# A change to a kernel

A Trainium2 kernel in Tile. Each change is traced through the code before it is run; then its result is given, and at the end why.

## The inputs

From the reference program:

~~~python
D_MODEL = 1024
BATCH = 1
SEQ = 2048
DEPTH = 1
GRID_W = 64
CTX_LEN = 256
N_MOD = 6
H_ATTN = 8
KV_ATTN = 2
HD_ATTN = 64
GQA_GROUP = H_ATTN // KV_ATTN
ATTN_WIDTH = H_ATTN * HD_ATTN
KV_WIDTH = KV_ATTN * HD_ATTN
ROPE_THETA = 10000.0
ROPE_PAIRS_AXIS = HD_ATTN // 4
Q_BLOCK = 128
H_GDN = 4
DK_GDN = 128
DV_GDN = 128
GDN_QK = H_GDN * DK_GDN
GDN_QKV_WIDTH = H_GDN * (2 * DK_GDN + DV_GDN)
GDN_WIDTH = H_GDN * DV_GDN
GDN_CHUNK = 64
SHORT_CONV = 3
MIX_WIDTH = ATTN_WIDTH + GDN_WIDTH
IN_SPLITS = (ATTN_WIDTH, KV_WIDTH, KV_WIDTH, GDN_QKV_WIDTH, GDN_WIDTH, H_GDN, H_GDN, H_GDN, H_GDN)
IN_WIDTH = ATTN_WIDTH + 2 * KV_WIDTH + GDN_QKV_WIDTH + GDN_WIDTH + 4 * H_GDN
D_FF = 2816
FFN_CONV = 3
EPS = 1e-6
kernel_name = "hymba_style_attn_gdn_dit_block"
_drawn_inputs = setup_inputs
def setup_inputs(seed: int = 0) -> dict:
    key = jax.random.key(seed)
    ks = jax.random.split(key, 24)
    f32 = jnp.float32
    L = DEPTH
    def normal(k, shape, scale):
        return scale * jax.random.normal(k, shape, f32)
    def gain(k, shape):
        return 1.0 + 0.05 * jax.random.normal(k, shape, f32)
    a_log = jnp.log(jax.random.uniform(ks[12], (2, L, H_GDN), f32, 1.0, 16.0))
    dt = jnp.exp(jax.random.uniform(ks[13], (2, L, H_GDN), f32, float(np.log(1e-3)), float(np.log(1e-1))))
    dt_bias = dt + jnp.log(-jnp.expm1(-dt))
    return {
        "x": normal(ks[0], (BATCH, SEQ, D_MODEL), 1.0),
        "c": normal(ks[1], (BATCH, D_MODEL), 1.0),
        "ctx": normal(ks[2], (BATCH, CTX_LEN, D_MODEL), 1.0),
        "c_ctx": normal(ks[3], (D_MODEL,), 1.0),
        "w_mod": normal(ks[4], (L, D_MODEL, N_MOD * D_MODEL), 0.5 * D_MODEL ** -0.5),
        "b_mod": normal(ks[5], (L, N_MOD * D_MODEL), 0.02),
        "norm1_g": gain(ks[6], (L, D_MODEL)),
        "w_in": normal(ks[7], (L, D_MODEL, IN_WIDTH), D_MODEL ** -0.5),
        "q_norm_g": gain(ks[8], (L, HD_ATTN)),
        "k_norm_g": gain(ks[9], (L, HD_ATTN)),
        "attn_out_g": gain(ks[10], (L, ATTN_WIDTH)),
        "conv_qkv_w": normal(ks[11], (L, SHORT_CONV, GDN_QKV_WIDTH), SHORT_CONV ** -0.5),
        "a_log_f": a_log[0],
        "a_log_b": a_log[1],
        "dt_bias_f": dt_bias[0],
        "dt_bias_b": dt_bias[1],
        "gdn_norm_g": gain(ks[14], (L, DV_GDN)),
        "w_out": normal(ks[15], (L, MIX_WIDTH, D_MODEL), MIX_WIDTH ** -0.5),
        "norm2_g": gain(ks[16], (L, D_MODEL)),
        "w_up": normal(ks[17], (L, D_MODEL, 2 * D_FF), D_MODEL ** -0.5),
        "ffn_conv_w": normal(ks[18], (L, FFN_CONV, 2 * D_FF), FFN_CONV ** -0.5),
        "ffn_conv_b": normal(ks[19], (L, 2 * D_FF), 0.02),
        "w_down": normal(ks[20], (L, D_FF, D_MODEL), D_FF ** -0.5),
        "final_norm_g": gain(ks[21], (D_MODEL,)),
    }
def setup_inputs(seed=0):
    import zlib
    import numpy as np
    out = dict(_drawn_inputs(seed))
    spreads = {}
    factors = {'ctx': 5.204,
     'norm1_g': 4.635,
     'q_norm_g': 8.0,
     'k_norm_g': 8.0,
     'attn_out_g': 25.66,
     'a_log_f': 3.335,
     'gdn_norm_g': 7.881,
     'norm2_g': 3.79,
     'ffn_conv_b': 8.0}
    for name, (base, spread) in spreads.items():
        noise = np.random.default_rng([zlib.crc32(name.encode()), seed]).standard_normal(out[name].shape)
        drawn = base * np.exp(spread * noise) if base else spread * noise
        out[name] = jnp.asarray(drawn.astype(out[name].dtype))
    for name, factor in factors.items():
        out[name] = (out[name] * factor).astype(out[name].dtype)
    return out
~~~

## The kernel

This version passes the check below. Parts that the changes do not touch are left out, as marked.

~~~python
import re
from contextlib import ExitStack, contextmanager
import numpy as np
import concourse.bass as bass
import concourse.tile as tile
from concourse import mybir
from concourse._compat import with_exitstack
F32 = mybir.dt.float32
F32R = mybir.dt.float32r
F16 = mybir.dt.float16
BF16 = mybir.dt.bfloat16
AF = mybir.ActivationFunctionType
ALU = mybir.AluOpType
AX = mybir.AxisListType.X
PSUM = bass.MemoryType.PSUM
DRAM = bass.MemoryType.DRAM
P = 128
D = 1024
KT = D // P
T = 2048
TC = 256
NCH = T // 512
NTT = T // P
NCC = TC // P
NCK = NCC + NTT
HD = 64
HA = 8
KV = 2
HG = 4
NG = 12
DFF = 2816
NJ = DFF // P
EPS = 1e-6
BIG = 1e30
DW = 1.1
PSHIFT = 8.317766166719343
VTOP = 1024.0
YB, UB = 3, 3
RINGS = dict(s=2, o=2, g=4, p=4, hp=2, lp=2, ht=1, lt=1, q=2, h=4, fa=1, at=1, fb=2, tT=1, tk=1, st=2, t=2, fin=1)
EXPS = ((0, 8), (8, NCK))
XB, LATER, KVW, DTB = 13, 2, 10.0, 5
SQG, ADDG, LOG = (), (3, 5, 7), (1, 4, 6)
HI, LO = 6, 17
C_C, C_CC, C_BM, C_N1, C_N2, C_FN, C_CQ, C_FC, C_FB = 0, 8, 16, 64, 72, 80, 88, 124, 256
C_END = 300
R_Q, R_K, R_AO, R_GN, R_AL, R_DT, R_END = 0, 64, 128, 640, 768, 776, 784
K_ID, K_ONE, K_TLF, K_TLB, K_OFF, K_OFB, K_SUF, K_SUB, K_SEL = 0, 128, 256, 384, 512, 640, 768, 896, 1024
K_LV = 1088
K_END = K_LV + 128 + 2 * 6 * 64
B_ID, B_MSF, B_MSB, B_MIF, B_MIB, B_ER = 0, 128, 256, 384, 512, 640
B_END = 768
# ... lines 52 to 55 left out
    parts = [
        r == c,
        np.ones((P, P)),
        (r <= c) & half,
        (r >= c) & half,
        (r < 64) & (c >= 64),
# ... lines 62 to 93 left out
def view_shape(pattern, shape, sizes):
    left, right = (re.findall(r"\([^)]*\)|\S+", s) for s in pattern.split("->"))
    dims = dict(sizes)
    for tok, n in zip(left, shape):
        names = tok.strip("()").split()
        free = [x for x in names if x not in dims]
        known = int(np.prod([dims[x] for x in names if x in dims]))
        for x in free:
            dims[x] = n // known
    return [int(np.prod([dims[x] for x in tok.strip("()").split()])) for tok in right]
class Lazy:
    def __init__(self, root, shape, dtype, box=None, steps=()):
        self.root, self.shape, self.dtype, self.steps = root, list(shape), dtype, steps
        self.direct = box is None
        self.box = box or [(0, n) for n in shape]
    def _next(self, shape, step, dtype=None, box=None):
        return Lazy(self.root, shape, dtype or self.dtype, box or self.box, self.steps + (step,))
    def __getitem__(self, idx):
        idx = idx if isinstance(idx, tuple) else (idx,)
        shape, box = [], []
        for d, n in enumerate(self.shape):
            i = idx[d] if d < len(idx) else slice(None)
            a, b, _ = i.indices(n) if isinstance(i, slice) else (i, i + 1, 1)
            box.append((a, b))
            if isinstance(i, slice):
                shape.append(b - a)
        return self._next(shape, lambda x: x[idx], box=box if self.direct else None)
    def rearrange(self, pattern, **sizes):
        return self._next(view_shape(pattern, self.shape, sizes), lambda x: x.rearrange(pattern, **sizes))
    def unsqueeze(self, i):
        return self._next(self.shape[:i] + [1] + self.shape[i:], lambda x: x.unsqueeze(i))
    def broadcast_to(self, shape):
        return self._next(shape, lambda x: x.broadcast_to(shape))
    def bitcast(self, dtype):
        return self._next(self.shape, lambda x: x.bitcast(dtype), dtype=dtype)
    def get(self):
        x = self.root.real()
        for s in self.steps:
            x = s(x)
        return x
class Ring:
    def __init__(self, bufs):
        self.free, self.made, self.given = [0.0] * bufs, {}, {}
class Root:
    def __init__(self, name, make, ring, tile_=None, psum=False):
        self.name, self.psum = name, psum
        self.make, self.ring, self.tile = make, ring, tile_
        self.writers, self.readers, self.ops, self.stays = [], [], set(), 0
    def real(self):
        if self.tile is None:
            self.tile = self.make()
        return self.tile
class Planned:
    def __init__(self, eng):
        self.eng, self.calls, self.dur, self.move, self.turns = eng, [], 0.0, 0.0, False
        self.deps, self.behind, self.allocs = set(), set(), []
class PlanEngine:
    def __init__(self, plan, key, engine):
        self.plan, self.key, self.engine = plan, key, engine
    def __getattr__(self, name):
        return lambda **kw: self.plan.add(self.key, getattr(self.engine, name), name, kw)
class Plan:
    LAG = dict(PE=200.0, S=250.0, V=170.0, G=170.0, SY=60.0)
    TILE = 14.0
    ISSUED, SEEN = 1275.0, 930.0
    OWN = dict(PE=0.0, S=60.0, V=60.0, G=60.0, SY=0.0)
    def __init__(self, tc, *psum):
        self.tc, self.psum, self.ops, self.rings, self.open = tc, psum, [], {}, None
        self.track, self.spent, self.gate = None, {}, None
        nc = tc.nc
        for key, e in (("PE", nc.tensor), ("V", nc.vector), ("S", nc.scalar), ("G", nc.gpsimd), ("SY", nc.sync)):
            setattr(self, key, PlanEngine(self, key, e))
    def tile(self, pool, shape, dtype, tag, name, bufs):
        ring = self.rings.setdefault((id(pool), tag), Ring(bufs))
        root = Root(name, lambda: pool.tile(shape, dtype, tag=tag, name=name, bufs=bufs), ring, psum=any(pool is x for x in self.psum))
        return Lazy(root, shape, dtype)
    def wrap(self, tile_, shape, dtype):
        return Lazy(Root(None, None, None, tile_), shape, dtype)
    @staticmethod
    def keep(tiles):
        for t in tiles:
            t.root.stays = 1
    @contextmanager
    def group(self):
        self.open = []
        yield
        self.open = None
    @staticmethod
    def cost(eng, name, kw):
        def src(x):
            return isinstance(x, Lazy) and x.root.psum
# ... lines 185 to 226 left out
            def hit(es):
                for o, b in es:
                    if o != i and all(p < q2 and p2 < q for (p, q), (p2, q2) in zip(b, v.box)):
                        op.deps.add(o)
# ... lines 231 to 253 left out
    def order(self, weights):
# ... lines 255 to 262 left out
        def lag(a, b):
            return 0.0 if a.move else self.OWN[a.eng] if a.eng == b.eng else self.LAG[a.eng]
# ... lines 265 to 278 left out
        free = dict.fromkeys(self.LAG, 0.0)
# ... lines 280 to 294 left out
        for _ in range(n):
# ... lines 296 to 338 left out
            for s in succ[i] + issued[i]:
                left[s] -= 1
                if not left[s]:
                    pool[ops[s].eng].append(s)
        return sorted(range(n), key=lambda i: (start[i], i)), start, end
    def issue(self, weights):
        order, start, end = self.order(weights)
        with self.tc.manual_schedule():
            for i in order:
                for fn, kw in self.ops[i].calls:
                    fn(**{k: v.get() if isinstance(v, Lazy) else v for k, v in kw.items()})
class Direct:
    def __init__(self, nc):
        self.PE, self.V, self.S, self.G, self.SY = nc.tensor, nc.vector, nc.scalar, nc.gpsimd, nc.sync
    def tile(self, pool, shape, dtype, tag, name, bufs):
        return pool.tile(shape, dtype, tag=tag, name=name, bufs=bufs)
    @contextmanager
    def group(self):
        yield
@with_exitstack
def kernel_body(
    ctx: ExitStack,
    tc: tile.TileContext,
    xt, ct, cols_d, rows_d, k32_d, kb_d, rope_d,
    wm1, wm2, wig, wiq, wiz, wikv, wo, wu, wd,
    out, probe=None, upto=9,
):
    nc = tc.nc
    V, S, G, PE, SY = nc.vector, nc.scalar, nc.gpsimd, nc.tensor, nc.sync
    const = ctx.enter_context(tc.tile_pool(name="const", bufs=1))
    dram = ctx.enter_context(tc.tile_pool(name="dram", bufs=1, space=DRAM))
    gsc = dram.tile([NCK, P, 6, 512], F32, name="gsc")
    qsc = dram.tile([NTT, P, HA, P], F32, name="qsc")
    ksc = dram.tile([NCK, P, KV, P], F32, name="ksc")
    vsc = dram.tile([NCK, P, 128], F32, name="vsc")
    zsc = dram.tile([NTT, P, 512], F32, name="zsc")
    osc = dram.tile([NTT, P, 512], F32, name="osc")
    osm = dram.tile([NTT, P, 512], F32, name="osm")
    oat = dram.tile([NTT, P, 512], F32, name="oat")
    x1c = dram.tile([P, KT, T + 2], F32, name="x1c")
    h2c = dram.tile([NCH, P, KT, 512], F32, name="h2c")
    hcd = dram.tile([P, 2, KT, TC], F32, name="hcd")
    rsc = dram.tile([2, NCK, HG, 12, 3, P], BF16, name="rsc")
    cols = const.tile([P, C_END], F32, name="cols")
    SY.dma_start(out=cols, in_=cols_d)
    k32 = const.tile([P, K_TLF], F32, name="k32")
    SY.dma_start(out=k32, in_=k32_d[:, 0:K_TLF])
    ident = k32[:, K_ID:K_ID + P]
    ones = k32[:, K_ONE:K_ONE + P]
    mhalf = const.tile([P, 1], F32, name="mhalf")
    G.memset(mhalf, -0.5)
    mod2 = const.tile([P, 32], F32, name="mod2")
    aff2 = const.tile([P, 8], F32, name="aff2")
    p12 = ExitStack()
    c1 = p12.enter_context(tc.tile_pool(name="c1", bufs=1, side="right"))
    kdec = c1.tile([P, NCK, 8], F32, name="kdec")
    kbe = c1.tile([P, NCK, 8], F32, name="kbe")
    beta = c1.tile([P, NCK, 8], F32, name="beta")
    dlast = c1.tile([P, NCK, 8], F32, name="dlast")
    def rsqrt_pool(out, in_, n, scale, G=G):
        sh = list(out.shape)
        G.tensor_scalar(out=out, in0=in_, scalar1=scale, scalar2=EPS, op0=ALU.mult, op1=ALU.add)
        G.tensor_tensor(out=out, in0=out, in1=mhalf.broadcast_to(sh), op=ALU.pow)
    def rep_rstd(e, ps_pool, ps_tag, ps_bufs, rs_pool, rs_bufs, ps, w, tag):
        n, m = (w + P - 1) // P, min(P, w)
        rc = e.tile(rs_pool, [P, 2 * n], F32, "nrc", f"nrc_{tag}", rs_bufs)
        e.V.tensor_scalar(out=rc[:m], in0=ps[:m, :2 * n], scalar1=1.0 / D, scalar2=EPS, op0=ALU.mult, op1=ALU.add)
        e.G.tensor_tensor(out=rc[:m], in0=rc[:m], in1=mhalf[:m].broadcast_to([m, 2 * n]), op=ALU.pow)
        rs = e.tile(ps_pool, [P, 512], F32, ps_tag, f"nrs_{tag}", ps_bufs)
        dg = e.tile(rs_pool, [P, n, m], F32, "ndg", f"ndg_{tag}", rs_bufs)
        for i in range(n):
            e.V.tensor_scalar(out=dg[:m, i, :], in0=ident[:m, :m], scalar1=rc[:m, 2 * i:2 * i + 1], scalar2=None,
                              op0=ALU.mult)
        e.PE.matmul(out=rs[:, :w], lhsT=ones[:m, :], rhs=dg[:m].rearrange("p a b -> p (a b)"), start=True, stop=True)
        return rs[:, :w]
    def norm_stats(sq_pool, ps_pool, rs_pool, x, w, tag):
        acc = sq_pool.tile([P, w], F32, tag="nacc", name=f"nacc_{tag}")
        for k in range(KT):
            if k == 0:
                S.activation(out=acc, in_=x[:, k, :], func=AF.Square)
            else:
                sq = sq_pool.tile([P, w], F32, tag="nsq", name=f"nsq_{tag}_{k}", bufs=2)
                S.activation(out=sq, in_=x[:, k, :], func=AF.Square)
                V.tensor_tensor(out=acc, in0=acc, in1=sq, op=ALU.add)
        ps = ps_pool.tile([P, 512], F32, tag="nps", name=f"nps_{tag}")
        for i, a in enumerate(range(0, w, P)):
            b = min(a + P, w)
            PE.matmul(out=ps[:b - a, 2 * i:2 * i + 2], lhsT=acc[:, a:b], rhs=ones[:, 0:2], start=True, stop=True)
        return rep_rstd(Direct(nc), ps_pool, "nps", 1, rs_pool, 2, ps, w, tag)
    def prods(ps, hi_l, lo_l, hi_r, lo_r, n, first=True, last=True):
        for k in range(n):
            st = first and k == 0
            en = last and k == n - 1
            PE.matmul(out=ps, lhsT=hi_l(k), rhs=hi_r(k), start=st, stop=False)
            PE.matmul(out=ps, lhsT=hi_l(k), rhs=lo_r(k), start=False, stop=False)
            PE.matmul(out=ps, lhsT=lo_l(k), rhs=hi_r(k), start=False, stop=en)
    def split_ring(pool, src, kt, nm, bufs=3):
        raw = pool.tile([P, 8, P], F32, tag="raw", name=f"raw_{nm}", bufs=2)
        SY.dma_start(out=raw[:, :kt], in_=src)
        ws = pool.tile([P, 2, 8, P], F32R, tag="ws", name=f"ws_{nm}", bufs=bufs)
        S.copy(out=ws[:, 0, :kt], in_=raw[:, :kt])
        G.tensor_tensor(out=ws[:, 1, :kt], in0=raw[:, :kt], in1=ws[:, 0, :kt].bitcast(F32), op=ALU.subtract)
        return ws
    p1 = ExitStack()
    hpool = p1.enter_context(tc.tile_pool(name="hpool", bufs=1, reuse_waits="tile"))
    ps1 = p1.enter_context(tc.tile_pool(name="ps1", bufs=3, space=PSUM, reuse_waits="tile"))
    pst = p1.enter_context(tc.tile_pool(name="pst", bufs=2, space=PSUM, reuse_waits="tile"))
    psn = p1.enter_context(tc.tile_pool(name="psn", bufs=1, space=PSUM, reuse_waits="tile"))
    pq = ExitStack()
    xp = pq.enter_context(tc.tile_pool(name="xp", bufs=XB, side="right", reuse_waits="tile"))
    np_ = pq.enter_context(tc.tile_pool(name="np", bufs=1, side="right", reuse_waits="tile"))
    def load_w(e, src, nm_):
        ws = []
        for k in range(KT):
            if k % 2 == 0:
                raw = e.tile(xp, [P, 2, 256], F32, "x", f"raw_{nm_}{k}", XB)
                e.SY.dma_start(out=raw, in_=src[:, k:k + 2, :])
            w = e.tile(xp, [P, 2, 256], F32R, "x", f"ws_{nm_}{k}", XB)
            e.S.copy(out=w[:, 0, :], in_=raw[:, k % 2, :])
            e.V.tensor_tensor(out=w[:, 1, :], in0=raw[:, k % 2, :], in1=w[:, 0, :].bitcast(F32), op=ALU.subtract)
            ws.append(w)
        return ws
    def tokproj(e, h, ws, n, nm_):
        ps = e.tile(ps1, [P, 512], F32, "pp", f"pq_{nm_}", 3)
        for k in range(KT):
            with e.group():
                e.PE.matmul(out=ps[:, :n], lhsT=h(0, k), rhs=ws[k][:, 0, :], start=k == 0, stop=False)
                e.PE.matmul(out=ps[:, :n], lhsT=h(0, k), rhs=ws[k][:, 1, :], start=False, stop=False)
                e.PE.matmul(out=ps[:, :n], lhsT=h(1, k), rhs=ws[k][:, 0, :], start=False, stop=k == KT - 1)
        return ps
    later = []
    def run_later(keep):
        while len(later) > keep:
            later.pop(0)()
    def rope_table(e, wk, rows, nm, c, ro, sc):
        t12 = e.tile(wk, [P, 4, 2, 64], F32, "t12", f"t12{nm}{c}", 3)
        e.SY.dma_start(out=t12, in_=rope_d[:, 4 * c:4 * c + 4])
# ... lines 476 to 486 left out
    def headnorm(e, wk, ps, nh, nm_):
        pv = ps.rearrange("p (h d) -> p h d", d=HD)
        sq = e.tile(wk, [P, 4, HD], F32, "sq", f"hsq_{nm_}", 1)[:, :nh, :]
        e.S.activation(out=sq, in_=pv, func=AF.Square)
        ss = e.tile(wk, [P, 4], F32, "ss", f"hss_{nm_}", 3)[:, :nh]
        e.V.tensor_reduce(out=ss, in_=sq, axis=AX, op=ALU.add)
        rsqrt_pool(ss, ss, nh, 1.0 / HD, G=e.G)
        y = e.tile(wk, [P, 4, HD], F32, "hn", f"hn_{nm_}", 2)[:, :nh, :]
        e.V.tensor_tensor(out=y, in0=pv, in1=ss.unsqueeze(2).broadcast_to([P, nh, HD]), op=ALU.mult)
        return y
    def rope(e, wk, y, nh, i, t12, nm_):
        b = e.tile(wk, [P, 4, HD], F32, "rb", f"rb_{nm_}", 1)[:, :nh, :]
        for hf in range(2):
            o = slice(32 * hf, 32 * hf + 32)
            oo = slice(32 - 32 * hf, 64 - 32 * hf)
            e.G.tensor_tensor(out=b[:, :, o], in0=y[:, :, oo],
                            in1=t12[:, i, 1, o].unsqueeze(1).broadcast_to([P, nh, 32]), op=ALU.mult)
        a = e.tile(wk, [P, 4, HD], F32, "ra", f"ra_{nm_}", 2)[:, :nh, :]
        e.V.tensor_tensor(out=a, in0=y, in1=t12[:, i, 0, :].unsqueeze(1).broadcast_to([P, nh, HD]), op=ALU.mult)
        e.V.tensor_tensor(out=a, in0=a, in1=b, op=ALU.add)
        return a
    def put(e, wk, a, nh, nm_, dst):
        st = e.tile(wk, [P, 4, 2, HD], F32R, "st", f"st_{nm_}", 3)[:, :nh]
        e.S.copy(out=st[:, :, 0, :], in_=a)
        e.V.tensor_tensor(out=st[:, :, 1, :], in0=a, in1=st[:, :, 0, :].bitcast(F32), op=ALU.subtract)
        def fin():
            pt = e.tile(pst, [P, 512], F32, "pt", f"pt_{nm_}", 2)
            with e.group():
                for h in range(nh):
                    e.PE.transpose(out=pt[:, h * P:(h + 1) * P],
                                 in_=st[:, h].rearrange("p a b -> p (a b)").bitcast(F32), identity=ident)
            qt = e.tile(wk, [P, 4, P], F32, "qt", f"qt_{nm_}", 2)[:, :nh]
            e.S.copy(out=qt, in_=pt[:, :nh * P].rearrange("p (h t) -> p h t", t=P))
            e.SY.dma_start(out=dst, in_=qt)
        later.append(fin)
        run_later(LATER)
    def front(plan, wk):
        V, S, G, PE, SY = plan.V, plan.S, plan.G, plan.PE, plan.SY
        mk = plan.tile
        def once(pool, shape, dtype, name):
            return mk(pool, shape, dtype, name, name, 1)
        def place(i, f, dtype, name):
            return mk(hpool, [P, KT, 512], dtype, f"h{i}{f}", name, 1)
# ... lines 530 to 552 left out
        def stats(i, x):
# ... lines 554 to 567 left out
            return rep_rstd(plan, pst, "pb", 2, np_, 1, ps, w, f"a{i}")
        def affine(i, x, rs, hi, lo, k):
            b = 1 if i < 0 else 0
            hf = hi.bitcast(F32)
            V.scalar_tensor_tensor(out=x, in0=x, scalar=aff1[:, k, b:b + 1], in1=rs, op0=ALU.mult, op1=ALU.mult)
            S.activation(out=hi, in_=x, func=AF.Identity, bias=mod1[:, k, b:b + 1])
            if k in LOG:
                G.tensor_scalar(out=x, in0=x, scalar1=mod1[:, k, b:b + 1], scalar2=None, op0=ALU.add)
                G.tensor_tensor(out=lo, in0=x, in1=hf, op=ALU.subtract)
            else:
                V.scalar_tensor_tensor(out=lo, in0=x, scalar=mod1[:, k, b:b + 1], in1=hf, op0=ALU.add,
                                       op1=ALU.subtract)
# ... lines 580 to 601 left out
        rs = stats(0, x)
        V.tensor_tensor(out=mod1, in0=mps[:, 0:32].rearrange("p (a b) -> p a b", b=2),
                        in1=cols[:, C_BM:C_BM + 16].unsqueeze(2).broadcast_to([P, 16, 2]), op=ALU.add)
        V.tensor_scalar(out=aff1, in0=mod1[:, 8:16, :], scalar1=1.0, scalar2=None, op0=ALU.add)
        V.tensor_tensor(out=aff1, in0=aff1, in1=cols[:, C_N1:C_N1 + 8].unsqueeze(2).broadcast_to([P, 8, 2]),
                        op=ALU.mult)
        plan.gate = last
        plan.track = "w"
        SY.dma_start(out=rows, in_=rows_d.partition_broadcast(P))
# ... lines 611 to 637 left out
        def of_chunk(tt):
            i, sl = tt // 4, slice((tt % 4) * P, (tt % 4 + 1) * P)
            return lambda f, k: hl[i][f][:, k, sl]
# ... lines 641 to 651 left out
        rs = stats(-1, x)
# ... lines 653 to 669 left out
    with tc.tile_pool(name="wk", bufs=2, reuse_waits="tile") as wk:
        hl, ab, rows, sil, ws = front(Plan(tc, ps1, pst, psn), wk)
        direct = Direct(nc)
        def of_chunk(tt):
            sl = slice((tt % 4) * P, (tt % 4 + 1) * P)
            return lambda f, k: hl[tt // 4][f][:, k, sl]
# ... lines 676 to 686 left out
    def decay_setup():
        pb = ExitStack()
        bp = pb.enter_context(tc.tile_pool(name="bp", bufs=1, side="right", reuse_waits="tile"))
        bparts = {}
        with tc.tile_pool(name="dp", bufs=1, side="right", reuse_waits="tile") as dp:
            tri = dp.tile([P, K_SEL - K_TLF], F32, name="tri")
            SY.dma_start(out=tri, in_=k32_d[:, K_TLF:K_SEL])
            def tm(k):
                return tri[:, k - K_TLF:k - K_TLF + P]
            x = dp.tile([P, NCK, 16], F32, name="spx")
# ... lines 697 to 699 left out
            e = dp.tile([P, NCK, 16], F32, name="spe")
# ... lines 701 to 703 left out
            s_ = dp.tile([P, NCK, 16], F32, name="sps")
# ... lines 705 to 707 left out
            s2 = dp.tile([P, NCK, 16], F32, name="sps2")
# ... lines 709 to 715 left out
            na = dp.tile([P, 8], F32, name="na")
            S.activation(out=na, in_=rows[:, R_AL:R_AL + 8], func=AF.Exp)
            g = dp.tile([P, NCK, 8], F32, name="g")
            V.scalar_tensor_tensor(out=g, in0=x[:, :, 0:8], scalar=-1.0,
                                   in1=na.unsqueeze(1).broadcast_to([P, NCK, 8]), op0=ALU.mult, op1=ALU.mult)
            lnb = dp.tile([P, NCK, 8], F32, name="lnb")
# ... lines 722 to 724 left out
            sums = dp.tile([P, 3, NCK, 8], F32, name="sums")
            for a, (kf, kbk) in enumerate(((K_OFF, K_OFB), (K_TLF, K_TLB), (K_SUF, K_SUB))):
                ps = pst.tile([P, 512], F32, tag="pb", name=f"dsum{a}")
# ... lines 728 to 733 left out
            ps = pst.tile([P, 512], F32, tag="pb", name="dtot")
# ... lines 735 to 737 left out
            gbl = dp.tile([P, NCK, 8], F32, name="gbl")
# ... lines 739 to 742 left out
            for nm, src in (("off", sums[:, 0]), ("loc", sums[:, 1]), ("gbl", gbl)):
                r = dp.tile([P, NCK, 8], F32, tag="rest", name=f"rest_{nm}")
                cur = src
                for j in range(3):
                    b = bp.tile([P, 2, NCK, 4], BF16, name=f"bp_{nm}{j}")
# ... lines 748 to 754 left out
        with tc.tile_pool(name="dr", bufs=1, side="right", reuse_waits="tile") as dp:
            b16 = dp.tile([P, P], BF16, name="b16")
            V.tensor_copy(out=b16, in_=ident)
            for d in range(2):
                rt = dp.tile([n4, 12, 3, P], BF16, tag="rt", name=f"rt{d}")
                G.memset(rt, 1.0)
                for nm, sets in (("off", ((0, 0, 1.0), (1, 1, -1.0), (2, 0, 1.0))),
                                 ("loc", ((1, 1, -1.0), (2, 0, 1.0))), ("gbl", ((0, 0, 1.0),))):
                    for j in range(3):
                        pt = pst.tile([P, 1024], BF16, tag="pb", name=f"rtp{d}{nm}{j}")
# ... lines 765 to 774 left out
    rp = rpx.enter_context(tc.tile_pool(name="rp", bufs=1, reuse_waits="tile"))
    def load_g(blk):
        ws = rp.tile([P, 2, KT, P], F32R, tag="ws", name=f"ws_g{blk}", bufs=2)
        for kh in range(2):
            raw = rp.tile([P, 4, P], F32, tag="raw", name=f"raw_g{blk}_{kh}", bufs=3)
            SY.dma_start(out=raw, in_=wig[blk, :, 4 * kh:4 * kh + 4, :])
            S.copy(out=ws[:, 0, 4 * kh:4 * kh + 4], in_=raw)
            G.tensor_tensor(out=ws[:, 1, 4 * kh:4 * kh + 4], in0=raw, in1=ws[:, 0, 4 * kh:4 * kh + 4].bitcast(F32),
                            op=ALU.subtract)
        return ws
    with tc.tile_pool(name="zp", bufs=2, reuse_waits="tile") as zp_:
        for hf in range(2):
            for tt in range(NTT):
# ... lines 788 to 793 left out
                zt = zp_.tile([P, 256], F32, tag="zt", name=f"zt_{n_}")
# ... lines 795 to 802 left out
    with ExitStack() as pg:
        hcp = pg.enter_context(tc.tile_pool(name="hcp", bufs=1, side="right", reuse_waits="tile"))
        hc = hcp.tile([P, 2, KT, TC], F32R, name="hc")
        up = pg.enter_context(tc.tile_pool(name="up", bufs=1, reuse_waits="tile"))
        tp = pg.enter_context(tc.tile_pool(name="tp", bufs=2, reuse_waits="tile"))
        def tokens_front(blk, y, ck0, nt, nm):
# ... lines 809 to 811 left out
            pt = pst.tile([P, 512], F32, tag="pt", name=f"pt_{nm}")
# ... lines 813 to 815 left out
            def scaled(engines, src, sc, slot):
                for d, eng in enumerate(engines):
                    kd = tp.tile([P, 4, P], F32, tag="dt", name=f"kd_{nm}_{d}", bufs=DTB)
                    if eng is S:
                        for i in range(nt):
                            S.activation(out=kd[:, i, :], in_=src[:, i, :], func=AF.Copy,
                                         scale=sc[:, ck0 + i, 4 * d + h:4 * d + h + 1])
                    else:
                        eng.tensor_tensor(out=kd[:, :nt], in0=src, in1=sc[:, ck0:ck0 + nt, 4 * d + h].unsqueeze(2)
                                          .broadcast_to([P, nt, P]), op=ALU.mult)
                    SY.dma_start(out=gsc[ck0:ck0 + nt, :, slot + 2 * d, hs].rearrange("c p f -> p c f"), in_=kd[:, :nt])
# ... lines 827 to 829 left out
            tk = tp.tile([P, 4, P], F32, tag="tk", name=f"tk_{nm}")
            sq = tp.tile([P, 4, P], F32, tag="sq", name=f"sq_{nm}", bufs=1)
            S.activation(out=sq[:, :nt], in_=pv, func=AF.Square)
            ss = tp.tile([P, 4], F32, tag="ss", name=f"ss_{nm}")
# ... lines 834 to 842 left out
            def back():
                pb = pst.tile([P, 512], F32, tag="pb", name=f"pb_{nm}")
                for i in range(nt):
                    PE.transpose(out=pb[:, i * P:(i + 1) * P], in_=tk[:, i, :], identity=ident)
                dt_ = tp.tile([P, 4, P], F32, tag="dt", name=f"dt_{nm}", bufs=DTB)
                S.copy(out=dt_[:, :nt], in_=pb[:, :w].rearrange("p (a b) -> p a b", b=P))
                SY.dma_start(out=gsc[ck0:ck0 + nt, :, 0 if kind == 1 else 5, hs].rearrange("c p f -> p c f"),
                             in_=dt_[:, :nt])
            return back
        mps2 = psn.tile([P, 512], F32, tag="nps", name="mps2")
        def mod_piece(cb):
            parts = []
            for kh in range(2):
                w = rp.tile([P, 4, P], F32, tag="raw", name=f"wm2_{cb}_{kh}", bufs=3)
                SY.dma_start(out=w, in_=wm2[cb, :, 4 * kh:4 * kh + 4, :])
                G.tensor_tensor(out=w, in0=w, in1=sil[:, 4 * kh:4 * kh + 4, 0:1].broadcast_to([P, 4, P]), op=ALU.mult)
                acc = tp.tile([P, P], F32, tag="wacc", name=f"wacc_{cb}_{kh}", bufs=2)
                V.tensor_reduce(out=acc, in_=w.rearrange("p k f -> p f k"), axis=AX, op=ALU.add)
                parts.append(acc)
            V.tensor_tensor(out=parts[0], in0=parts[0], in1=parts[1], op=ALU.add)
            PE.matmul(out=mps2[:, 2 * cb:2 * cb + 2], lhsT=parts[0], rhs=ones[:, 0:2], start=True, stop=True)
        def conv(blk, c, u, w):
            y = up.tile([P, 512], F32, tag="y", name=f"y{blk}_{c}", bufs=YB)[:, :w]
            for j in range(3):
                cw = cols[:, C_CQ + 3 * blk + j:C_CQ + 3 * blk + j + 1]
                if j == 0:
                    V.tensor_scalar(out=y, in0=u[:, 0:w], scalar1=cw, scalar2=None, op0=ALU.mult)
                else:
                    V.scalar_tensor_tensor(out=y, in0=u[:, j:j + w], scalar=cw, in1=y, op0=ALU.mult, op1=ALU.add)
            S.activation(out=y, in_=y, func=AF.Silu)
            return blk, y, 0 if c < 0 else NCC + 4 * c, w // P, f"{blk}_{c}"
        fronts, backs = [], []
        mods = list(range(32))
        def drain(n):
            while len(backs) > (n if blk < 8 else 0):
                backs.pop(0)()
            while len(fronts) > n:
                b = tokens_front(*fronts.pop(0))
                if b:
                    backs.append(b)
        for blk in range(NG):
# ... lines 884 to 887 left out
            for c in ([-1] if blk >= 4 else []) + list(range(NCH)):
                h_, w = ((hc[:, 0], hc[:, 1]), TC) if c < 0 else (hl[c], 512)
                ps = ps1.tile([P, 512], F32, tag="pp", name=f"pg_{blk}_{c}")
                prods(ps[:, :w], lambda k: ws[:, 0, k, :], lambda k: ws[:, 1, k, :],
                      lambda k: h_[0][:, k, :], lambda k: h_[1][:, k, :], KT)
                u = up.tile([P, 514], F32, tag="u", name=f"u_{blk}_{c}", bufs=UB)
# ... lines 894 to 909 left out
        V.tensor_tensor(out=mod2, in0=mps2[:, 0:64].rearrange("p (a b) -> p a b", b=2)[:, :, 0],
                        in1=cols[:, C_BM + 16:C_BM + 48], op=ALU.add)
        V.tensor_scalar(out=aff2, in0=mod2[:, 16:24], scalar1=1.0, scalar2=None, op0=ALU.add)
        V.tensor_tensor(out=aff2, in0=aff2, in1=cols[:, C_N2:C_N2 + 8], op=ALU.mult)
# ... lines 914 to 916 left out
    c2 = pc.enter_context(tc.tile_pool(name="c2", bufs=1, side="right", reuse_waits="tile"))
    kb = c2.tile([P, B_ER], BF16, name="kb")
    er = c2.tile([12, P], BF16, name="er")
    i16 = c2.tile([P, HG * P], F16, name="i16")
    lv16 = c2.tile([P, K_END - K_LV], F16, name="lv16")
# ... lines 922 to 925 left out
        V.tensor_copy(out=i16[:, h * P:(h + 1) * P], in_=ident)
# ... lines 927 to 931 left out
    ak = p2.enter_context(tc.tile_pool(name="ak", bufs=1, reuse_waits="tile"))
    aq = p2.enter_context(tc.tile_pool(name="aq", bufs=2, reuse_waits="tile"))
    gin = p2.enter_context(tc.tile_pool(name="gin", bufs=2, reuse_waits="tile"))
    gs = p2.enter_context(tc.tile_pool(name="gs", bufs=2, reuse_waits="tile"))
    gh = p2.enter_context(tc.tile_pool(name="gh", bufs=8, reuse_waits="tile"))
    gf = p2.enter_context(tc.tile_pool(name="gf", bufs=5, reuse_waits="tile"))
    ap = p2.enter_context(tc.tile_pool(name="ap", bufs=4, side="right", reuse_waits="tile"))
    psa = p2.enter_context(tc.tile_pool(name="psa", bufs=1, space=PSUM, reuse_waits="tile"))
    plan = Plan(tc, psa)
    loaded = []
    def attention(plan):
        V, S, G, PE, SY = plan.V, plan.S, plan.G, plan.PE, plan.SY
        pieces = [(a, min(a + 4, NCK)) for a in range(0, NCK, 4)]
        VW = 130
        def load_q(qb):
            qt = plan.tile(aq, [P, 2, HA, P], F32R, "q", f"q_{qb}", RINGS["q"])
            q = SY if qb else G
            q.dma_start(out=qt[:, 0].bitcast(F32), in_=qsc[qb])
            q.dma_start(out=qt[0:64, 1].bitcast(F32), in_=qsc[qb][64:128])
            q.dma_start(out=qt[64:128, 1].bitcast(F32), in_=qsc[qb][0:64])
            return qt
        def psum(n_, tag):
            return plan.tile(psa, [P, 512], F32, tag, n_, RINGS[tag])
        qt = load_q(0)
        kst = plan.tile(ak, [P, NCK, KV, P], F32R, "kst", "kst", 1)
# ... lines 957 to 959 left out
        vst = plan.tile(ak, [P, NCK, KV, VW], F16, "vst", "vst", 1)
        vtop = plan.tile(ak, [P, KV], F32, "vtop", "vtop", 1)
        def values():
            raw = plan.tile(ap, [P, NCK, KV * HD], F32, "p", "vraw", RINGS["p"])
            G.dma_start(out=raw, in_=vsc.rearrange("c p x -> p c x"))
            vm = plan.tile(ak, [P, KV], F32, "vm", "vm", 1)
# ... lines 966 to 970 left out
            mt = plan.tile(ak, [KV, 1], F32, "vmt", "vm1", 1)
            V.tensor_reduce(out=mt, in_=pt[:KV, :P], axis=AX, op=ALU.max)
            dg = plan.tile(ak, [KV, KV], F32, "vmd", "vmd", 1)
# ... lines 974 to 977 left out
            vi = plan.tile(ak, [P, KV], F32, "vi", "vi", 1)
# ... lines 979 to 985 left out
        for qb in range(NTT):
            oacc = plan.tile(aq, [P, 512], F32, "oacc", f"oacc_{qb}", 2)
            for hd in range(HA):
                g = hd // (HA // KV)
                nm = f"{qb}_{hd}"
                pr = plan.tile(ap, [P, NCK, P], F32, "p", f"p_{nm}", RINGS["p"])
                mx = plan.tile(aq, [P, len(pieces)], F32, "mx", f"mx_{nm}", 4)
# ... lines 993 to 1002 left out
                nmx = plan.tile(aq, [P, 1], F32, "nmx", f"nmx_{nm}", 4)
# ... lines 1004 to 1009 left out
                hp = plan.tile(ap, [P, NCK, P], F16, "hp", f"hp_{nm}", RINGS["hp"])
                lp = plan.tile(ap, [P, NCK, P], F16, "lp", f"lp_{nm}", RINGS["lp"])
# ... lines 1012 to 1018 left out
                ht = plan.tile(ap, [P, NCK, P], F16, "ht", f"ht_{nm}", RINGS["ht"])
# ... lines 1020 to 1023 left out
                lt = plan.tile(ap, [P, NCK, P], F16, "lt", f"lt_{nm}", RINGS["lt"])
# ... lines 1025 to 1038 left out
                if hq == HA // KV - 1:
                    ov = ops[:, :(HA // KV) * (HD + 1)].rearrange("p (h x) -> p h x", h=(HA // KV))
                    rt = plan.tile(aq, [P, (HA // KV)], F32, "rinv", f"rinv_{nm}", 2)
# ... lines 1042 to 1054 left out
    FT = {n: (t, RINGS[t]) for t, ns in (("fa", "db qe"), ("at", "at"), ("fb", "ti rv vn o")) for n in ns.split()}
    def h4(t):
        return t.rearrange("p (h x) -> p h x", h=HG)
    def chunk_of(d, step):
        return step if d == 0 else ((NCC - 1 - step) if step < NCC else NCK + NCC - 1 - step)
    def delta(plan, d):
        V, S, G, PE, SY = plan.V, plan.S, plan.G, plan.PE, plan.SY
        s0 = None
        ys = [None]
        for l in range(1, 7):
            y = plan.tile(gh, [P, 512], F16, f"y{d}{l}", f"y{d}{l}", 1)
# ... lines 1066 to 1070 left out
        for step in range(NCK):
# ... lines 1072 to 1078 left out
            tT = plan.tile(gin, [P, 2, 512], F32, f"tT{d}", f"tT_{nm}", RINGS["tT"])
# ... lines 1080 to 1082 left out
            tk = plan.tile(gin, [P, 2, 512], F32, f"tk{d}", f"tk_{nm}", RINGS["tk"])
            q.dma_start(out=tk, in_=gsc[ck, :, 1 + 2 * d:3 + 2 * d, :])
            rws = plan.tile(gs, [12, HG, 3, P], BF16, f"rows{d}", f"rows_{nm}", 1)
            q.dma_start(out=rws, in_=rsc[d, ck].rearrange("h r s t -> r h (s t)"))
            plan.gate = None
            def bank(n_):
                return plan.tile(psa, [P, 512], F32, "g", f"{n_}_{nm}", RINGS["g"])
            def f32t(n_):
                ring, bufs = FT[n_]
                return plan.tile(gf, [P, 512], F32, f"{ring}{d}", f"{n_}_{nm}", bufs)
            def f16t(n_):
                return plan.tile(gh, [P, 512], F16, f"h{d}", f"{n_}_{nm}", RINGS["h"])
            def scaled(out, src, sc):
                G.tensor_tensor(out=h4(out), in0=h4(src), in1=sc[:, ck, 4 * d:4 * d + 4].unsqueeze(2)
                                .broadcast_to([P, HG, P]), op=ALU.mult)
            def half(x, b, i):
                return x.rearrange("p (c two b) -> p c two b", two=2, b=b)[:, :, i, :]
            def cols_of(x, b):
                return x.rearrange("p (c b) -> p c b", b=b)
            def heads_of(x, b):
                return x.rearrange("p (h c b) -> p h c b", h=HG, b=b)
            def half_heads(x, b, i):
                return x.rearrange("p (h c two b) -> p h c two b", h=HG, two=2, b=b)[:, :, :, i, :]
# ... lines 1106 to 1113 left out
            def gram(i):
                pk = bank("pkq" if i else "pkk")
                with plan.group():
                    for h in range(HG):
                        PE.matmul(out=pk[:, hs[h]], lhsT=tT[:, 0, hs[h]], rhs=tT[:, i, hs[h]], start=True, stop=True)
                return pk
# ... lines 1120 to 1124 left out
            both_t = plan.tile(gh, [P, 2, 512], F16, f"t{d}", f"t_{nm}", RINGS["t"])
# ... lines 1126 to 1210 left out
            if not last:
# ... lines 1212 to 1215 left out
                s1 = plan.tile(gs, [P, 512], F32, f"s{d}", f"s_{nm}", RINGS["st"])
# ... lines 1217 to 1221 left out
            if lat:
# ... lines 1223 to 1232 left out
                else:
                    fin = plan.tile(gf, [P, 2, 512], F32, "fin", f"fin_{nm}", RINGS["fin"])
# ... lines 1235 to 1257 left out
    w3 = p3.enter_context(tc.tile_pool(name="w3", bufs=1, reuse_waits="tile"))
    psn = p3.enter_context(tc.tile_pool(name="psn3", bufs=1, space=PSUM, reuse_waits="tile"))
    pt3 = p3.enter_context(tc.tile_pool(name="pt3", bufs=2, space=PSUM, reuse_waits="tile"))
    ps3 = p3.enter_context(tc.tile_pool(name="ps3", bufs=5, space=PSUM, reuse_waits="tile"))
    hp3 = p3.enter_context(tc.tile_pool(name="hp3", bufs=1, side="right", reuse_waits="tile"))
    def load_h2(pool, tag, bufs, tb):
        h2 = hp3.tile([P, 2, KT, 512], F32R, tag="h2", name=f"h2_{tb}")
        for k in range(KT):
            raw = pool.tile([P, 512], F32, tag=tag, name=f"h2raw_{tb}_{k}", bufs=bufs)
            SY.dma_start(out=raw, in_=h2c[tb, :, k, :])
            S.copy(out=h2[:, 0, k, :], in_=raw)
            V.tensor_tensor(out=h2[:, 1, k, :], in0=raw, in1=h2[:, 0, k, :].bitcast(F32), op=ALU.subtract)
        return h2
    with ExitStack() as p3a:
        x3 = p3a.enter_context(tc.tile_pool(name="x3", bufs=2, reuse_waits="tile"))
        s3 = p3a.enter_context(tc.tile_pool(name="s3", bufs=2, reuse_waits="tile"))
        ol3 = p3a.enter_context(tc.tile_pool(name="ol3", bufs=2, reuse_waits="tile"))
        zc = s3.tile([P, KT], F32, name="zc", bufs=1)
        G.memset(zc, 0.0)
        SY.dma_start(out=x1c[:, :, 0], in_=zc)
        SY.dma_start(out=x1c[:, :, T + 1], in_=zc)
        pend = None
        def mixed(tb, i, ol):
            lt = 4 * tb + i
            raw = s3.tile([P, 3, 512], F32, tag="oraw", name=f"oraw_{lt}", bufs=4)
# ... lines 1283 to 1286 left out
            sq = s3.tile([P, 512], F32, tag="osq", name=f"osq_{lt}")
            ss = s3.tile([P, 1 + HG], F32, tag="oss", name=f"oss_{lt}")
            S.activation(out=sq, in_=oa, func=AF.Square, accum_out=ss[:, 0:1])
            sg = s3.tile([P, 512], F32, tag="osq", name=f"osg_{lt}")
# ... lines 1291 to 1299 left out
            def turn():
                for j, src in enumerate((oa, og)):
                    pt = pt3.tile([P, 512], F32, tag="pt", name=f"pto_{lt}_{j}")
                    for k in range(4):
                        PE.transpose(out=pt[:, k * P:(k + 1) * P], in_=src[:, k * P:(k + 1) * P], identity=ident)
                    hi, lo = (ol[:, f, 4 * j:4 * j + 4, i * P:(i + 1) * P] for f in range(2))
                    pv = pt.rearrange("p (k t) -> p k t", k=4)
                    S.copy(out=hi, in_=pv)
                    V.tensor_tensor(out=lo, in0=pv, in1=hi.bitcast(F32), op=ALU.subtract)
            return turn
        def new_ol(tb):
            return ol3.tile([P, 2, KT, 512], F32R, tag="ol", name=f"ol_{tb}")
# ... lines 1312 to 1315 left out
        for n, tb in enumerate(order):
# ... lines 1317 to 1319 left out
            xv = x3.tile([P, KT, 512], F32, tag="x", name=f"x3_{tb}")
            SY.dma_start(out=xv, in_=xt[tb])
            for cb in range(KT):
                ws = split_ring(w3, wo[cb], KT, f"o{tb}_{cb}")
                ps = ps3.tile([P, 512], F32, tag="pp", name=f"po_{tb}_{cb}")
# ... lines 1325 to 1328 left out
                if n + 1 < len(order):
                    if cb % 2:
                        turn()
                    else:
                        turn = mixed(order[n + 1], cb // 2, nxt)
                if cb == 1 and pend:
                    pend()
                if cb == 4 and n + 1 == len(order):
                    h2 = load_h2(s3, "osq", 2, 0)
            SY.dma_start(out=x1c[:, :, 1 + tb * 512:1 + (tb + 1) * 512], in_=xv)
            def pend(xv=xv, tb=tb):
                rs = norm_stats(s3, psn, s3, xv, 512, f"b{tb}")
                for k in range(KT):
                    V.scalar_tensor_tensor(out=xv[:, k, :], in0=xv[:, k, :], scalar=aff2[:, k:k + 1], in1=rs,
                                           op0=ALU.mult, op1=ALU.mult)
                    S.activation(out=xv[:, k, :], in_=xv[:, k, :], func=AF.Identity, bias=mod2[:, 8 + k:9 + k])
                SY.dma_start(out=h2c[tb], in_=xv)
        pend()
    if upto <= 5:
        if probe:
            probe(nc, locals())
        return
    h4p = p3.enter_context(tc.tile_pool(name="h4p", bufs=1, reuse_waits="tile"))
    hd4 = p3.enter_context(tc.tile_pool(name="hd4", bufs=1, reuse_waits="tile"))
    s4 = p3.enter_context(tc.tile_pool(name="s4", bufs=2, reuse_waits="tile"))
    carry = s4.tile([P, 2 * NJ, 2], F32, name="carry", bufs=1)
    G.memset(carry, 0.0)
    pend = None
    for tb in range(NCH):
        W = 514 if tb == NCH - 1 else 512
        cuts = [(0, 258), (258, 514)] if W > 512 else [(0, 512)]
        if h2 is None:
            h2 = load_h2(s4, "pc", 3, tb)
        hid = []
        for j in range(NJ):
            halves = []
            for f in range(2):
                b = 2 * j + f
                ws = split_ring(w3, wu[b], KT, f"u{tb}_{b}")
                ps = ps3.tile([P, 512], F32, tag="pp", name=f"pu_{tb}_{b}")
                prods(ps, lambda k: ws[:, 0, k, :], lambda k: ws[:, 1, k, :],
                      lambda k: h2[:, 0, k, :], lambda k: h2[:, 1, k, :], KT)
                ue = s4.tile([P, 516], F32, tag="ue", name=f"ue_{tb}_{b}", bufs=3)
                G.tensor_copy(out=ue[:, 0:2], in_=carry[:, b, :])
# ... lines 1373 to 1377 left out
                cv = s4.tile([P, 514], F32, tag="cv", name=f"cv_{tb}_{b}", bufs=3)
# ... lines 1379 to 1388 left out
            hd = hd4.tile([P, 2, 514], F32R, tag="hid", name=f"hid_{tb}_{j}", bufs=NJ)
            S.copy(out=hd[:, 0, :W], in_=vl[:, :W])
            G.tensor_tensor(out=hd[:, 1, :W], in0=vl[:, :W], in1=hd[:, 0, :W].bitcast(F32), op=ALU.subtract)
            hid.append(hd)
            if j == 1 and pend:
                pend()
        h2 = None
        x2 = h4p.tile([P, KT, 514], F32, tag="x2", name=f"x2_{tb}")
        for cb in range(KT):
            pss_ = [ps3.tile([P, 512], F32, tag="pp", name=f"pdn_{tb}_{cb}_{i}") for i in range(len(cuts))]
            for a in range(0, NJ, 8):
                n = min(8, NJ - a)
                ws = split_ring(w3, wd[cb, :, a:a + n, :], n, f"d{tb}_{cb}_{a}")
                for i, (c0, c1) in enumerate(cuts):
                    prods(pss_[i][:, :c1 - c0], lambda k: ws[:, 0, k, :], lambda k: ws[:, 1, k, :],
                          lambda k: hid[a + k][:, 0, c0:c1], lambda k: hid[a + k][:, 1, c0:c1], n,
                          first=a == 0, last=a + n == NJ)
            xp_ = s4.tile([P, 514], F32, tag="pc", name=f"x1p_{tb}_{cb}", bufs=3)
            SY.dma_start(out=xp_[:, :W], in_=x1c[:, cb, tb * 512:tb * 512 + W])
            for i, (c0, c1) in enumerate(cuts):
                V.scalar_tensor_tensor(out=x2[:, cb, c0:c1], in0=pss_[i][:, :c1 - c0],
                                       scalar=mod2[:, 24 + cb:25 + cb], in1=xp_[:, c0:c1],
                                       op0=ALU.mult, op1=ALU.add)
        def pend(x2=x2, tb=tb, W=W):
            for c0 in range(0, W, 512):
                c1 = min(W, c0 + 512)
                rs = norm_stats(s4, psn, s4, x2[:, :, c0:c1], c1 - c0, f"f{tb}_{c0}")
                for k in range(KT):
                    V.scalar_tensor_tensor(out=x2[:, k, c0:c1], in0=x2[:, k, c0:c1],
                                           scalar=cols[:, C_FN + k:C_FN + k + 1], in1=rs, op0=ALU.mult, op1=ALU.mult)
            SY.dma_start(out=out[tb, :, :, 0:W], in_=x2[:, :, 0:W])
    pend()
    p3.close()
def col_tiles(v):
    return np.ascontiguousarray(v.reshape(-1, P).T)
def weight_blocks(w, n):
    k, m = w.shape
    return np.ascontiguousarray(w.reshape(k // P, P, m // n, n).transpose(2, 1, 0, 3))
def lay_out(x, c, ctx, c_ctx, w_mod, b_mod, norm1_g, w_in, q_norm_g, k_norm_g, attn_out_g, conv_qkv_w,
# ... lines 1428 to 1432 left out
    conv = conv_qkv_w[0].reshape(3, NG, P).transpose(2, 1, 0).reshape(P, NG * 3)
    perm = np.arange(2 * NJ).reshape(2, NJ).T.reshape(-1)
    fconv = ffn_conv_w[0].reshape(3, 2 * NJ, P)[:, perm].transpose(2, 1, 0).reshape(P, 2 * NJ * 3)
    cols = np.concatenate(
        [col_tiles(c[0]), col_tiles(c_ctx), col_tiles(b_mod[0]), col_tiles(norm1_g[0]), col_tiles(norm2_g[0]),
         col_tiles(final_norm_g), conv, fconv, ffn_conv_b[0].reshape(2 * NJ, P)[perm].T], axis=1)
    rows = np.concatenate([q_norm_g[0], k_norm_g[0], attn_out_g[0], gdn_norm_g[0], a_log_f[0], a_log_b[0],
                           dt_bias_f[0], dt_bias_b[0]])
    wmb = weight_blocks(w_mod[0], P)
    return dict(
# ... lines 1443 to 1448 left out
        wo=weight_blocks(w_out[0], P), wu=np.ascontiguousarray(weight_blocks(w_up[0], P)[perm]),
        wd=weight_blocks(w_down[0], P),
    )
_ORDER = ["xt", "ct", "cols", "rows", "k32", "kb", "rope", "wm1", "wm2", "wig", "wiq", "wiz", "wikv", "wo", "wu", "wd"]
def kernel(**inputs):
# ... lines 1454 to 1458 left out
    for name in _ORDER:
        a = np.ascontiguousarray(laid[name])
        arrays[f"in_{name}"] = a
        args.append(nc.dram_tensor(f"in_{name}", a.shape, mybir.dt.from_np(a.dtype), kind="ExternalInput").ap())
    out = nc.dram_tensor("out_0", (NCH, P, KT, 514), F32, kind="ExternalOutput").ap()
    with tile.TileContext(nc, schedule_with_timeline_sim=True) as tc:
        kernel_body(tc, *args, out)
    r = run_bass_kernel_spmd(nc, [arrays], core_ids=[0])
    o = r.results[0]["out_0"]
    parts = [o[i][:, :, (1 if i == 0 else 0):(513 if i == NCH - 1 else 512)] for i in range(NCH)]
    full = np.concatenate(parts, axis=2)
    return np.ascontiguousarray(full.transpose(2, 1, 0)).reshape(1, T, D)
~~~

## The check

Each version is built for the chip and then run in the instruction-level simulator with its race detector on. The run must end, and the outputs must be finite and agree with the reference within bounds. A version can fail by a data race, a semaphore race, a deadlock, NaN or inf, wrong values, a read of memory that it has not written, or a refusal by the build. The simulator fills memory that was never written with NaN and refuses most reads of bytes that still belong to an earlier tile. Tile gives a tile its slot at its first write; tiles of one tag take their slots in the order in which the code first writes them, while other ready work may be reordered; a deadlock over slots is found when the kernel is built.

## Change 1, to the kernel above

~~~diff
--- before.py
+++ after.py
@@ -1396,27 +1396,38 @@
         x2 = h4p.tile([P, KT, 514], F32, tag="x2", name=f"x2_{tb}")
         for cb in range(KT):
             pss_ = [ps3.tile([P, 512], F32, tag="pp", name=f"pdn_{tb}_{cb}_{i}") for i in range(len(cuts))]
-            for a in range(0, NJ, 8):
-                n = min(8, NJ - a)
-                ws = split_ring(w3, wd[cb, :, a:a + n, :], n, f"d{tb}_{cb}_{a}")
-                for i, (c0, c1) in enumerate(cuts):
-                    prods(pss_[i][:, :c1 - c0], lambda k: ws[:, 0, k, :], lambda k: ws[:, 1, k, :],
-                          lambda k: hid[a + k][:, 0, c0:c1], lambda k: hid[a + k][:, 1, c0:c1], n,
-                          first=a == 0, last=a + n == NJ)
+            parts = [(a, min(8, NJ - a)) for a in range(0, NJ, 8)]
+            def down(i, a, n, ws):
+                c0, c1 = cuts[i]
+                prods(pss_[i][:, :c1 - c0], lambda k: ws[:, 0, k, :], lambda k: ws[:, 1, k, :],
+                      lambda k: hid[a + k][:, 0, c0:c1], lambda k: hid[a + k][:, 1, c0:c1], n,
+                      first=a == 0, last=a + n == NJ)
+            def split_down(a, n):
+                return split_ring(w3, wd[cb, :, a:a + n, :], n, f"d{tb}_{cb}_{a}")
+            if len(cuts) > 1 and cb == KT - 1:
+                split = [(a, n, split_down(a, n)) for a, n in parts]
+                for i in range(len(cuts)):
+                    for p in split:
+                        down(i, *p)
+            else:
+                for a, n in parts:
+                    ws = split_down(a, n)
+                    for i in range(len(cuts)):
+                        down(i, a, n, ws)
             xp_ = s4.tile([P, 514], F32, tag="pc", name=f"x1p_{tb}_{cb}", bufs=3)
             SY.dma_start(out=xp_[:, :W], in_=x1c[:, cb, tb * 512:tb * 512 + W])
             for i, (c0, c1) in enumerate(cuts):
                 V.scalar_tensor_tensor(out=x2[:, cb, c0:c1], in0=pss_[i][:, :c1 - c0],
                                        scalar=mod2[:, 24 + cb:25 + cb], in1=xp_[:, c0:c1],
                                        op0=ALU.mult, op1=ALU.add)
-        def pend(x2=x2, tb=tb, W=W):
-            for c0 in range(0, W, 512):
-                c1 = min(W, c0 + 512)
+        def pend(x2=x2, tb=tb, cuts=cuts):
+            for c0, c1 in cuts:
                 rs = norm_stats(s4, psn, s4, x2[:, :, c0:c1], c1 - c0, f"f{tb}_{c0}")
                 for k in range(KT):
                     V.scalar_tensor_tensor(out=x2[:, k, c0:c1], in0=x2[:, k, c0:c1],
                                            scalar=cols[:, C_FN + k:C_FN + k + 1], in1=rs, op0=ALU.mult, op1=ALU.mult)
-            SY.dma_start(out=out[tb, :, :, 0:W], in_=x2[:, :, 0:W])
+                    if k % 4 == 3:
+                        SY.dma_start(out=out[tb, :, k - 3:k + 1, c0:c1], in_=x2[:, k - 3:k + 1, c0:c1])
     pend()
     p3.close()
 def col_tiles(v):
~~~

### Trace

1. The diff, hunk by hunk.
 - `parts` lists (a, n) over NJ = 22: (0, 8), (8, 8), (16, 6).
 - `down(i, a, n, ws)` wraps the `prods` call into `pss_[i]`, tag "pp" of `ps3`.
 - `split_down` wraps `split_ring`, tags "raw" (2 slots) and "ws" (3 slots) of `w3`.
 - For the last `cb` of a two-cut `tb`, all three weight splits come first, then cut 0 over all parts, then cut 1. Otherwise the old order stays.
 - `pend` binds `cuts` instead of `W` and walks the cuts, so `norm_stats` receives w = 512 for tb 0..2, and 258 then 256 for tb = 3. Before, tb = 3 gave 512 then 2.
 - The single store to `out` becomes two stores per cut, four k each.

2. Names and closures. `down` reads `cuts`, `pss_` and `hid` when called, within the same `cb` trip; `a`, `n` and `ws` are its parameters, and the lambdas are consumed inside `prods`. `for p in split: down(i, *p)` passes (a, n, ws) in that order. `P` is not touched by lowercase `p`. The `cuts=cuts` default pins the cuts for the `pend` that runs in the next `tb` at `j == 1`. The names are sound.

3. Do three live "ws" tiles deadlock on three slots? At tb = 3, cb = 7, the three `split_ring` calls need the slots used by cb = 6's three parts. Those tiles' last readers are cb = 6's matmuls, which come earlier in program order and wait on nothing from cb = 7. "raw" has 2 slots: the third raw needs the first one's readers, `S.copy` and `G.tensor_tensor`, to be done; these need only a ws slot, which is free by then. After the three splits no fourth ws is requested before the matmuls. The count is exactly 3 of `bufs=3`, and no cycle forms.

4. Accumulation in cb = 7. Cut 0 goes to `pss_[0][:, :258]`, cut 1 to `pss_[1][:, :256]`, each a whole-bank [P, 512] fp32 tile. For each, `first=a == 0` gives start on the first matmul and `last=a + n == NJ` (16 + 6 = 22) gives stop on the last. Running the two groups one after the other changes no sum. The part of 6 reads `ws[:, f, 0:6]`, which `split_ring` writes with `kt = 6`. `hid[a + k]` reaches 21, the last index. This closes on `prods`' own flags.

5. Stores. For k = 3 the slice is 0:4, for k = 7 it is 4:8; source and destination have shape [P, 4, c1-c0]. Each store follows the eight V writes that make its rows, on the same tile, so Tile orders it. Cuts 0:258 and 258:514 cover 0:514 of `out[3]`; tb 0..2 write 0:512 as before. Can the second cut's V writes disturb the first cut's store? Their columns are disjoint. Coverage is complete.

6. `norm_stats` with w = 512 (tb = 0, 1, 2). `range(0, 512, 128)` gives i = 0..3, each matmul writing 128 partitions of `ps[:, 2i:2i+2]`. In `rep_rstd`, n = 4, m = 128; `rc[:128]` reads `ps[:128, :8]`, all written. `dg` is [P, 4, 128], flattened to 512 columns, and the output is `rs[:, :512]`. All agree.

7. `norm_stats` with w = 256 (second cut of tb = 3). i = 0, 1; n = 2, m = 128; `dg` flattens to 256 and `rs[:, :256]` matches. The old w = 2 gave n = 1, m = 2, `dg[:2]` of 2 columns and `rs[:, :2]`, also matching.

8. `norm_stats` with w = 258 (first cut of tb = 3). `acc` is [P, 258], within the slot sized by the 512 tiles. `range(0, 258, 128)` gives a = 0, 128, 256 and b = 128, 256, 258. The third matmul is `out=ps[:2, 4:6], lhsT=acc[:, 256:258]`: it writes two partitions only. Who writes `ps[2:128, 4:6]`? No other line of `norm_stats` does.

9. `rep_rstd` at w = 258: `n, m = (w + P - 1) // P, min(P, w)` gives n = 385 // 128 = 3 and m = 128. The line `e.V.tensor_scalar(out=rc[:m], in0=ps[:m, :2 * n], ...)` reads `ps[0:128, 0:6]`. Partitions 2..127 of columns 4 and 5 have not been written for this tile. The "nps" ring has one slot, so those bytes hold the previous `nrs` tile's values. The Trainium skill's PSUM page says a matmul leaves inactive partitions' data untouched even in a written quadrant, so nothing fills them. This is an unwritten read on every schedule.

10. The shapes after it. `dg` is [P, 3, 128], and `dg[:m].rearrange("p a b -> p (a b)")` is [128, 384]. The call is `e.PE.matmul(out=rs[:, :w], lhsT=ones[:m, :], rhs=...)` with w = 258: a moving operand of 384 columns against an output of 258. The Trainium skill's TensorE page streams one output column per moving column, so these operands are not a legal pair: `n * m`, here 3·128, equals w only when w is a multiple of 128, or when w is below 128 and n = 1. 258 is neither. No line trims `dg` to w.

11. Is w = 258 really reached? `W = 514 if tb == NCH - 1` with NCH = 4 makes `cuts = [(0, 258), (258, 514)]` at tb = 3, and the final `pend()` after the loop runs `for c0, c1 in cuts`. The call is made once, while the kernel is traced.

12. Weighing. The slot count, the accumulation and the stores hold. Both faults sit in the first cut of the last `pend`, and both are certain. The 384-against-258 matmul is met when the instruction is built, before any simulation; the read of unwritten PSUM would be met only when running. The forecast is a refusal by the build over the matmul's operand shapes. Should the builder let that pair through, the simulator would stop at the unwritten `ps` read.

Verdict before the run: the build refuses it (chance of passing: 3 in 100).

### Result

The version was refused by the build.

~~~text
AssertionError: matmul output free dimension mismatch: expected 384 (rhs free dimension), but got 258
  line 1431, in kernel_body: pend()
  line 1425, in pend: rs = norm_stats(s4, psn, s4, x2[:, :, c0:c1], c1 - c0, f"f{tb}_{c0}")
  line 427, in norm_stats: return rep_rstd(Direct(nc), ps_pool, "nps", 1, rs_pool, 2, ps, w, tag)
  line 412, in rep_rstd: e.PE.matmul(out=rs[:, :w], lhsT=ones[:m, :], rhs=dg[:m].rearrange("p a b -> p (a b)"), start=True, stop=True)
~~~

## Trying a fix

Steps 9 and 10 found it: 384 is the flattened `dg` and 258 the `rs` width at `tb` = 3. `pend` must give `norm_stats` widths that are multiples of 128, or below 128; cutting each span there also cures the partly written `ps` read.

~~~diff
--- before.py
+++ after.py
@@ -1422,5 +1422,9 @@
                                        op0=ALU.mult, op1=ALU.add)
         def pend(x2=x2, tb=tb, cuts=cuts):
+            spans = []
             for c0, c1 in cuts:
+                mid = c1 - (c1 - c0) % P
+                spans += [(a, b) for a, b in ((c0, mid), (mid, c1)) if a < b]
+            for c0, c1 in spans:
                 rs = norm_stats(s4, psn, s4, x2[:, :, c0:c1], c1 - c0, f"f{tb}_{c0}")
                 for k in range(KT):
~~~

The last `pend` now walks 0:256, 256:258 and 258:514, and earlier ones keep 0:512. Widths 256, 2 and 512 make `dg` flatten to exactly `w`, and every element of `ps` that is read is written. The new spans have distinct names by `c0` and add no tile tags. The remaining risk is a fault that the refusal hid, such as the three held `ws` slots or the narrow two-column stores; both look sound, since each wait points backwards. Chance of passing: 91 in 100.

The patched version passed the check.

The run confirms that spans of widths 512, 256 and 2 pass the check; the patched version was not run on a chip. The patch cures the fault: the unequal operands and the partly written `ps` are both gone, and the early first cut stays. It gives up a single normalisation pass over that cut, which now takes two passes and four stores. `rep_rstd` could be mended instead, and it still cannot take a width such as 258.

## Why change 1 failed

The rule that decides the case is the builder's, stated by its message: outside FP8 DoubleRow, a matmul's output has the free dimension of its rhs. `rep_rstd` meets it only when `n * m` equals `w`. The same lines stood in the passing kernel, and the widths that `norm_stats` passed on there protected them: 4·128 = 512 and 1·2 = 2.

On a chip. The build refuses this version, so no program exists and nothing reaches a chip.

The trace in hindsight. The forecast was right. Step 10 decided it, and step 11 showed that the call is reached. Step 9's second fault, the read of partly written `ps`, was never met because the build stopped first (not run); the patched version does not have it, since none of its widths leaves a partly filled block behind a full one. The result settles the doubt left in step 12, whether the builder would let the unequal pair through: it does not. Names, ring slots and accumulation, closed in steps 2 to 4, stay unchanged in the patched version. The stores of step 5 keep their coverage, with the first cut's split at column 256, and that version passed.

To carry over. When a change passes a new width to a helper that rounds up to blocks of 128, recompute every operand's shape for that width, and check that the ragged last block writes every partition which the next line reads.
